# A change to a kernel

A Trainium2 kernel in raw Bass. Each change is traced through the code before it is run; then its result is given, and at the end why.

## The inputs

From the reference program:

~~~python
D_MODEL = 1024
BATCH = 1
SEQ = 512
DEPTH = 1
SB_HEADS = 8
SB_HEAD_DIM = 64
SB_WIDTH = SB_HEADS * SB_HEAD_DIM
Q_BLOCK = 128
CONV_WIDTH = D_MODEL // 2
CONV_K = 3
MEM_LEN = 256
MEM_HEADS = 4
MEM_HEAD_DIM = D_MODEL // MEM_HEADS
FFN_HIDDEN = -(-8 * D_MODEL // (3 * 256)) * 256
EPS = 1e-6
IN_SPLITS = (SB_WIDTH, SB_WIDTH, SB_WIDTH, CONV_WIDTH, CONV_WIDTH, CONV_WIDTH, D_MODEL, D_MODEL)
IN_WIDTH = sum(IN_SPLITS)
GRID_W = 64
CTX_LEN = 256
N_MIXERS = 2
N_MOD = 6
NORM_EPS = 1e-6
NA_HEADS = 16
NA_HEAD_DIM = D_MODEL // NA_HEADS
NA_WIN_H = 8
NA_WIN_W = 16
HY_FILTER_WIDTH = 64
HY_EMB_DIM = 33
HY_BANDS = (HY_EMB_DIM - 1) // 2
HY_SHORT_WIDTH = 3
HY_DECAY_TARGET = 1e-2
HY_SHORT_DECAY_PCT = 0.3
HY_LONG_DECAY_PCT = 1.5
D_FF = 2816
FFN_CONV_WIDTH = 3
_drawn_inputs = setup_inputs
def setup_inputs(seed=0):
    out = dict(first_inputs(seed))
    for name, value in second_inputs(seed + 1).items():
        if name != "x":
            out[name + "_2"] = value
    return out
def setup_inputs(seed=0):
    import zlib
    import numpy as np
    out = dict(_drawn_inputs(seed))
    spreads = {}
    factors = {'norm_mem_q': 8.0,
     'norm_mem_kv': 7.546,
     'l0_norm1_2': 8.0,
     'l0_na_q_gain_2': 8.0,
     'l0_na_k_gain_2': 8.0,
     'l0_na_rpb_2': 8.0,
     'l0_ffn_conv_b_2': 29.532,
     'l0_norm2_2': 7.713}
    for name, (base, spread) in spreads.items():
        noise = np.random.default_rng([zlib.crc32(name.encode()), seed]).standard_normal(out[name].shape)
        drawn = base * np.exp(spread * noise) if base else spread * noise
        out[name] = __import__('jax').numpy.asarray(drawn.astype(out[name].dtype))
    for name, factor in factors.items():
        out[name] = (out[name] * factor).astype(out[name].dtype)
    return out
~~~

## The kernel

This version passes the check below. Parts that the changes do not touch are left out, as marked.

~~~python
import math
from contextlib import ExitStack
import numpy as np
import concourse.bass as bass
from concourse import mybir
F32 = mybir.dt.float32
F32R = mybir.dt.float32r
ACT = mybir.ActivationFunctionType
ALU = mybir.AluOpType
AX = mybir.AxisListType
P = 128
SEQ, MEM, CTX, D = 512, 256, 256, 1024
KT = D // P
# ... lines 14 to 18 left out
FH = FT // 2
# ... lines 20 to 23 left out
C_IDENT, C_TRI, C_ONES, C_MASK, C_ONE, C_EPS, C_HEADS, C_WIN = 0, 128, 256, 384, 512, 513, 514, 516
# ... lines 25 to 41 left out
        after = LAYERS[n + 1][2] if n + 1 < stop else 0
# ... lines 43 to 82 left out
def program(nc, t, consts, out):
    tab = layer_table()
    n_units = sum(x[1] for x in tab.values())
    ctx = ExitStack()
    with ctx:
        base = 16512
        taken = [0]
        def place(name, off, shape, dt=F32):
            return nc.alloc_sbuf_tensor_at(name, shape, dt, offset=base + 4 * off)
        xT = place("xT", 0, [P, KT, SEQ])
        raw = [place(f"w_raw{s}", 4096 + 2048 * s, [P, 2048]) for s in range(2)]
# ... lines 94 to 102 left out
        G = 26368
        ident = cst[:, C_IDENT:C_IDENT + P]
# ... lines 105 to 115 left out
        V_MIX, V_MQ, V_MKV, V_FFN, V_FIN, V_N1, V_N2, V_CONV, V_C, V_CC, V_QG, V_KG, V_CB = \
# ... lines 117 to 177 left out
        hn_std = place("hn_std", 25936 + 296, [P, 24])
        hn_rstd = place("hn_rstd", 25936 + 320, [P, 24])
        q_hi = place("q_hi", G + 0, [P, KT, SEQ], F32R)
        q_raw = place("q_raw", G + 4096, [P, KT, SEQ])
        q_lo = place("q_lo", G + 4096, [P, KT, SEQ], F32R)
        k_hi = place("k_hi", G + 8192, [P, KT, SEQ], F32R)
        k_raw = place("k_raw", G + 12288, [P, KT, SEQ])
        k_lo = place("k_lo", G + 12288, [P, KT, SEQ], F32R)
        kc_hi = place("kc_hi", G + 16384, [P, KT, CTX], F32R)
        kc_raw = place("kc_raw", G + 18432, [P, KT, CTX])
        kc_lo = place("kc_lo", G + 18432, [P, KT, CTX], F32R)
        hc_hi = place("hc_hi", G + 20480, [P, KT, CTX], F32R)
        hc_lo = place("hc_lo", G + 22528, [P, KT, CTX], F32R)
# ... lines 191 to 200 stand in the diff
        np_hi = place("np_hi", 23552, [P, 2, 512], F32R)
        np_lo = place("np_lo", G + 24320, [P, 2, 512], F32R)
        vp = [place(f"vp{b}", G + 20480 + 768 * b, [P, SEQ + CTX]) for b in range(2)]
# ... lines 204 to 216 left out
        ps = ctx.enter_context(nc.psum_tensor("ps", [P, 8, 512], F32))
        def bank(n, cols=512):
            return ps[:, n, 0:cols]
# ... lines 220 to 222 left out
        w_hi, w_lo, pe_done, evac = sem("w_hi"), sem("w_lo"), sem("pe_done"), sem("evac")
# ... lines 224 to 254 left out
        hn_sq, hn_ps, hn_sd, hn_rd, hn_x, hn_r, hn_t, hn_hi, hn_lo = (sem(n) for n in (
            "hn_sq", "hn_ps", "hn_sd", "hn_rd", "hn_x", "hn_r", "hn_t", "hn_hi", "hn_lo"))
# ... lines 257 to 265 left out
            "gs_zero", "gs_done", "gc_step", "gl_done", "gf_done", "ga_hi"))
        out_T, out_sb, out_dma = sem("out_T"), sem("out_sb"), sem("out_dma")
        def hstat(with_context):
# ... lines 269 to 278 stand in the diff
        span = [0, 8, 24, 32]
        def grid(x):
            return x.rearrange("p (r c) -> p r c", c=GRID_W)
        def strips(x):
# ... lines 283 to 288 stand in the diff
            x_rows = t["x"].rearrange("b (n p) d -> (b n) p d", p=P)
            for n in range(TT):
                sp.dma_start(xn[:, n, :], x_rows[n]).then_inc(x_in[n], 16)
            def load(u, s, parts):
                if not isinstance(u, int) or u >= 2:
                    sp.wait_ge(w_lo, u - 1)
                for dst, src in parts:
                    sp.dma_start(dst, src).then_inc(w_dma[s], 16)
            def weights(name):
                return t[name].rearrange("l (k p) n -> p (l k) n", p=P)
            def pair_layer(name, w, col0=0):
                b, n, _, _ = tab[name]
                def body(i, s, last):
                    dst = raw[s][:, :].rearrange("p (k n) -> p k n", n=256)
                    load(b + i, s, [(dst[:, 4 * g:4 * g + 4, :], w[:, 4 * g:4 * g + 4, at(i * 256 + col0, 256)])
                                    for g in range(2)])
                over(sp, n, b, body)
            def two_layer(name, w, col_a, col_b):
                b, n, _, _ = tab[name]
                def body(i, s, last):
                    dst = raw[s][:, :].rearrange("p (k n) -> p k n", n=256)
                    load(b + i, s, [(dst[:, :, 128 * g:128 * g + 128], w[:, :, at(i * 128 + c, 128)])
                                    for g, c in enumerate((col_a, col_b))])
                over(sp, n, b, body)
            def down_layer(name, w, k0):
                b, n, _, _ = tab[name]
                def body(i, s, last):
                    dst = raw[s][:, 0:FH * P].rearrange("p (k n) -> p k n", n=P)
# ... lines 317 to 327 left out
            for i in range(n):
                s = (b + i) % 2
                dst = raw[s][:, :].rearrange("p (k n) -> p k n", n=256)
# ... lines 331 to 342 left out
            for i in range(n):
                s = (b + i) % 2
                col = (1024, 0, 2048)[i // 4] + 256 * (i % 4)
                dst = raw[s][:, :].rearrange("p (k n) -> p k n", n=256)
# ... lines 347 to 359 left out
        def _(act):
            act.dma_start(cst[:, :], consts).then_inc(cst_in, 16)
            vec = [(rowsA, V_MIX, "norm_mix", 8), (rowsA, V_MQ, "norm_mem_q", 8), (rowsA, V_MKV, "norm_mem_kv", 8),
# ... lines 363 to 366 left out
            for rows, r0, name, n in vec:
                src = t[name]
                letters = "abc"[:len(src.shape)]
                flat = src if len(src.shape) == 1 else src.rearrange(f"{' '.join(letters)} -> ({' '.join(letters)})")
# ... lines 371 to 376 left out
            def split_w(u, s, size):
# ... lines 378 to 380 left out
                act.activation(whi[s][:, 0:size], raw[s][:, 0:size], ACT.Copy).then_inc(w_hi, 1)
            def next_split(name, i, s, last):
                b, _, size, after = tab[name]
                if not last or after:
                    split_w(b + i + 1, 1 - s, after if last else size)
            def norm_std(n):
                act.wait_ge(stat_ps, n + 1)
                act.activation(std, bank(7)[:, 0:4], ACT.Sqrt, bias=eps, scale=1.0 / D).then_inc(std_done, 1)
# ... lines 389 to 396 stand in the diff
            act.activation(cstr[:, :], cst[:, 0:512], ACT.Copy).then_inc(cstr_done, 1)
            for n in range(TT):
                act.wait_ge(x_in[n], 16)
# ... lines 400 to 404 left out
            for k in range(1, KT, 2):
                act.wait_ge(xT_ps, KT * (TT - 1) + k + 1)
                act.activation(xT[:, k, :], bank(k), ACT.Copy).then_inc(xT_act, 1)
            split_w(0, 0, 2048)
            high_parts(0)
            b, n, _, _ = tab["qk"]
            for i in range(n):
                s = (b + i) % 2
                next_split("qk", i, s, i == n - 1)
                act.wait_ge(pe_done, b + i + 1)
                for m in range(2):
                    act.activation(qk_hi[:, 2 * i + m, :], bank(2 * s + m), ACT.Copy,
                                   scale=SB_DIM ** -0.5 if i < 2 else 1.0).then_inc(split_hi, 1)
            b, n, _, _ = tab["v"]
            for i in range(n):
                next_split("v", i, (b + i) % 2, i == n - 1)
            b, n, _, _ = tab["conv_in"]
            for i in range(n):
# ... lines 423 to 425 left out
                act.activation(usb[:, i % 2, :], bank(2 * s), ACT.Copy).then_inc(usb_done, 1)
            b, n, _, _ = tab["conv_gate"]
            for i in range(n):
                next_split("conv_gate", i, (b + i) % 2, i == n - 1)
                for m in range(2):
                    act.wait_ge(ybf_done, 2 * i + m + 1)
                    act.activation(yb_hi[:, 2 * i + m, :], ybf[:, m, :], ACT.Copy).then_inc(yb_hi_done, 1)
            for n in range(TT):
                act.wait_ge(vt_ps, n + 1)
                act.activation(v_hi[:, n, :], bank(n), ACT.Copy).then_inc(vt_hi, 1)
# ... lines 436 to 446 left out
            def sb_out(a, half, last):
                act.wait_ge(pv_ps, 2 * a + half + 1)
                rows = slice(64 * half, 64 * half + 64)
                act.activation(qk_hi[rows, at(a), :], ps[rows, 6 + half:7 + half, :], ACT.Copy).then_inc(o_hi_done, 1)
# ... lines 451 to 467 left out
            for k in range(KT):
                act.wait_ge(mc_T, k + 1)
                act.activation(hm_hi[:, k, :], bank(k % 4, MEM), ACT.Copy, scale=vcol(V_MKV + k)).then_inc(mc_hi, 1)
            b, n, _, _ = tab["gates"]
            def gates(i, s, last):
                next_split("gates", i, s, last)
                act.wait_ge(evac, b + i + 1)
# ... lines 475 to 477 left out
            for i in range(n):
                next_split("branch", i, (b + i) % 2, i == n - 1)
                for m in range(2):
                    act.wait_ge(mg_done, 2 * i + m + 1)
                    act.activation(h_hi[:, 2 * i + m, :], mg[:, m, :], ACT.Copy).then_inc(mg_hi, 1)
            def squares(name, per):
                act.preload_act_table(ACT.Sqrt)
                b, n, _, _ = tab[name]
                def body(i, s, last):
                    next_split(name, i, s, last)
                    act.wait_ge(evac, b + i + 1)
# ... lines 489 to 493 left out
            b, n, _, _ = tab["mem_kv"]
            for i in range(n):
# ... lines 496 to 504 stand in the diff
                        act.activation(km_hi[:, 2 * i + m, :], bank(2 * s + m, MEM), ACT.Copy).then_inc(split_hi, 1)
            for n in range(4):
                act.wait_ge(vt_ps, TT + n + 1)
                act.activation(vm_hi[:, n // 2, 512 * (n % 2):512 * (n % 2) + 512], bank(n), ACT.Copy).then_inc(vt_hi, 1)
            b, n, _, _ = tab["mem_q"]
            for i in range(n):
                s = (b + i) % 2
                next_split("mem_q", i, s, i == n - 1)
                act.wait_ge(pe_done, b + i + 1)
                for m in range(2):
                    act.activation(qm_hi[:, 2 * i + m, :], bank(2 * s + m), ACT.Copy,
# ... lines 516 to 518 left out
            def mem_out(g):
                for m in range(2):
                    act.wait_ge(mo_ps, 2 * g + m + 1)
                    act.activation(h_hi[:, 2 * g + m, :], bank(6 + m), ACT.Copy).then_inc(mo_hi, 1)
            for g in range(MEM_HEADS):
# ... lines 524 to 531 left out
                act.activation(pt_hi[:, :, :], ps[:, 4:6, :], ACT.Copy).then_inc(mp_hi, 1)
# ... lines 533 to 535 left out
            def up(name, count):
                b, n, _, _ = tab[name]
                def body(i, s, last):
                    next_split(name, i, s, last)
# ... lines 540 to 542 left out
                    act.activation(a_hi[:, at(i), :], af[:, at(s), :], ACT.Copy).then_inc(a_hi_done, 1)
# ... lines 544 to 546 left out
            over(act, n, b, lambda i, s, last: next_split("down0", i, s, last))
            up("up1", FH)
            squares("down1", 1)
# ... lines 550 to 555 stand in the diff
                    act.wait_ge(x_acc, (KT + 1) * 3 + k)
                act.activation(sq[:, k % 2, :], xT[:, k, :], ACT.Square).then_inc(x_sq, 1)
            def high_parts_shifted(n, shift, tb):
# ... lines 559 to 562 left out
            norm_std(3)
            high_parts_shifted(3, 0, tb3)
            def head_squares(src, j, src_c=None):
# ... lines 566 to 592 stand in the diff
                act.wait_ge(ns_max, g + 1)
                act.activation(sc[:, tau, 0:256], sc[:, tau, 0:256], ACT.Exp, bias=na_nmax[:, tau:tau + 1],
                               accum_out=na_den[:, 2 * tau:2 * tau + 1])
                act.activation(sc[:, tau, 256:512], ps[:, tau, 256:512], ACT.Exp, bias=na_nmax[:, tau:tau + 1],
                               accum_out=na_den[:, 2 * tau + 1:2 * tau + 2]).then_inc(ns_exp, 1)
            def na_v(buf, r, count):
                act.wait_ge(nv_ps, count)
                cols = 512 if r < 2 else 256
                act.activation(vt_h[buf][:, 4 * r:4 * r + cols // P, :].rearrange("p c n -> p (c n)"), bank(7, cols),
                               ACT.Copy).then_inc(nv_hi, 1)
            def na_out(a, half, count):
                act.wait_ge(no_ps, count)
                rows = slice(64 * half, 64 * half + 64)
                act.activation(q_hi[rows, at(a), :].rearrange("p o (r t c) -> p (o t) r c", t=4, c=16),
                               bank(6)[0:64, :].rearrange("p (t r c) -> p t r c", t=4, r=8), ACT.Copy).then_inc(no_hi, 1)
            def na_pair(a, buf, first=False, last=False):
                for st in range(8):
# ... lines 610 to 613 left out
                    act.activation(np_hi[:, st % 2, :], bank(4 + st % 2), ACT.Copy).then_inc(np_h, 1)
# ... lines 615 to 633 left out
            def up_conv(name, count):
                b, n, _, _ = tab[name]
                def body(i, s, last):
                    next_split(name, i, s, last)
                    act.wait_ge(pe_done, b + i + 1)
                    act.activation(gs[:, at(s), 1:1 + SEQ], ps[:, 2 * s + 1:2 * s + 2, :], ACT.Copy).then_inc(gs_done, 1)
# ... lines 640 to 642 left out
                    act.activation(a_hi[:, at(i), :], gf[:, at(s), :], ACT.Copy).then_inc(ga_hi, 1)
# ... lines 644 to 646 left out
            over(act, n, b, lambda i, s, last: next_split("ndown0", i, s, last))
            up_conv("nup1", FH)
            b, n, _, _ = tab["ndown1"]
            over(act, n, b, lambda i, s, last: next_split("ndown1", i, s, last))
        @block.vector
        def _(dve):
            v = nc.vector
            def split_w(u, s, size):
                dve.wait_ge(w_hi, u + 1)
                v.tensor_tensor(wlo[s][:, 0:size], raw[s][:, 0:size], whi[s][:, 0:size].bitcast(F32),
                                ALU.subtract).then_inc(w_lo, 1)
            def next_split(name, i, s, last):
                b, _, size, after = tab[name]
                if not last or after:
# ... lines 661 to 678 stand in the diff
            def norm_spread(n):
                dve.wait_ge(r_ps, n + 2)
            dve.wait_ge(vec_T, 1)
# ... lines 682 to 695 left out
            norm_apply(0, V_MIX)
            b, n, _, _ = tab["qk"]
            for i in range(n):
                s = (b + i) % 2
                next_split("qk", i, s, i == n - 1)
                for m in range(2):
                    j = 2 * i + m
                    dve.wait_ge(split_hi, j + 1)
                    last = v.scalar_tensor_tensor(qk_lo[:, j, :], bank(2 * s + m), SB_DIM ** -0.5 if i < 2 else 1.0,
                                                  qk_hi[:, j, :].bitcast(F32), ALU.mult, ALU.subtract)
                last.then_inc(evac, 1)
            b, n, _, _ = tab["v"]
            for i in range(n):
# ... lines 709 to 711 left out
                v.tensor_copy(vraw[:, 2 * i:2 * i + 2, :], ps[:, 2 * s:2 * s + 2, :]).then_inc(evac, 1)
            b, n, _, _ = tab["conv_in"]
            dve.wait_ge(cu_zero, 1)
            for i in range(n):
# ... lines 716 to 721 left out
                v.tensor_tensor(c[:, 2:2 + SEQ], bank(2 * s + 1), usb[:, i % 2, :], ALU.mult).then_inc(evac, 1)
                dve.wait_ge(evac, b + i + 1)
                v.tensor_scalar(cv[:, i, :], c[:, 2:2 + SEQ], vcol(V_CONV + 8 + i), None, ALU.mult).then_inc(conv_step, 1)
                for tap in (1, 0):
                    dve.wait_ge(conv_step, 3 * i + 2 - tap)
                    v.scalar_tensor_tensor(cv[:, i, :], c[:, tap:tap + SEQ], vcol(V_CONV + 4 * tap + i), cv[:, i, :],
                                           ALU.mult, ALU.add).then_inc(conv_step, 1)
            dve.wait_ge(conv_step, 12)
            b, n, _, _ = tab["conv_gate"]
            for i in range(n):
# ... lines 732 to 734 left out
                if i:
                    dve.wait_ge(evac, b + i)
# ... lines 737 to 742 left out
                last.then_inc(evac, 1)
            for n in range(TT):
                dve.wait_ge(vt_hi, n + 1)
                low(v_lo[:, n, :], bank(n), v_hi[:, n, :]).then_inc(vt_lo, 1)
            def sb(a, half, last):
# ... lines 748 to 754 left out
                low(sb_lo[half][:, :], sbS[half][:, :], sb_hi[half][:, :]).then_inc(sp_lo, 1)
# ... lines 756 to 758 left out
                low(sb_lo[half][:, :], sbT[half][:, :], sb_hi[half][:, :]).then_inc(wt_lo, 1)
                dve.wait_ge(o_hi_done, g)
                rows = slice(64 * half, 64 * half + 64)
                low(qk_lo[rows, at(a), :], ps[rows, 6 + half:7 + half, :], qk_hi[rows, at(a), :]).then_inc(o_lo_done, 1)
# ... lines 763 to 766 left out
            for n in range(4):
                v.tensor_scalar(mn[:, n, :], mn[:, n, :], rstd0[:, 4 + n:5 + n], None, ALU.mult).then_inc(mc_scaled, 1)
# ... lines 769 to 774 left out
            def gates(i, s, last):
                next_split("gates", i, s, last)
                dve.wait_ge(pe_done, b + i + 1)
                v.tensor_copy(sig[:, :, at(i), :], ps[:, 2 * s:2 * s + 2, :].rearrange("p b (o n) -> p b o n", o=1)).then_inc(evac, 1)
# ... lines 779 to 781 left out
            for i in range(n):
# ... lines 783 to 785 left out
                if i:
                    dve.wait_ge(evac, b + i)
# ... lines 788 to 796 left out
                for m in range(2):
                    j = 2 * i + m
                    dve.wait_ge(mg_hi, j + 1)
                    last = low(h_lo[:, j, :], mg[:, m, :], h_hi[:, j, :])
                last.then_inc(evac, 1)
            def update(name, per, norm=None, gate=None):
                b, n, _, _ = tab[name]
                def body(i, s, last):
                    next_split(name, i, s, last)
                    dve.wait_ge(pe_done, b + i + 1)
                    for m in range(per):
                        x = xT[:, at(i * per + m), :]
                        y = ps[:, 2 * s + m:2 * s + m + 1, :]
                        if gate is None:
                            r = v.tensor_tensor(x, x, y, ALU.add)
                        else:
                            r = v.scalar_tensor_tensor(x, y, modv[:, at(i * per + (gate + m))], x, ALU.mult, ALU.add)
                    r.then_inc(evac, 1)
                    for m in range(0 if norm is None else per):
# ... lines 816 to 818 left out
                if norm is not None:
# ... lines 820 to 823 left out
            for i in range(n):
                s = (b + i) % 2
                if i == 2:
# ... lines 827 to 834 stand in the diff
                        dve.wait_ge(split_hi, 8 + j + 1)
                        last = low(km_lo[:, j, :], bank(2 * s + m, MEM), km_hi[:, j, :])
                    last.then_inc(evac, 1)
                else:
                    dve.wait_ge(pe_done, b + i + 1)
                    v.tensor_copy(vmraw[:, 2 * i - 8:2 * i - 6, :], ps[:, 2 * s:2 * s + 2, 0:MEM]).then_inc(evac, 1)
            for n in range(4):
                dve.wait_ge(vt_hi, TT + n + 1)
                low(vm_lo[:, n // 2, 512 * (n % 2):512 * (n % 2) + 512], bank(n),
                    vm_hi[:, n // 2, 512 * (n % 2):512 * (n % 2) + 512]).then_inc(vt_lo, 1)
            b, n, _, _ = tab["mem_q"]
            for i in range(n):
                s = (b + i) % 2
                next_split("mem_q", i, s, i == n - 1)
                for m in range(2):
                    j = 2 * i + m
                    dve.wait_ge(split_hi, 16 + j + 1)
                    last = v.scalar_tensor_tensor(qm_lo[:, j, :], bank(2 * s + m), MEM_DIM ** -0.5,
                                                  qm_hi[:, j, :].bitcast(F32), ALU.mult, ALU.subtract)
                last.then_inc(evac, 1)
# ... lines 855 to 861 left out
            def mem_out(g):
                for m in range(2):
                    dve.wait_ge(mo_hi, 2 * g + m + 1)
                    low(h_lo[:, 2 * g + m, :], bank(6 + m), h_hi[:, 2 * g + m, :]).then_inc(mo_lo, 1)
            mem_max(0)
            for g in range(MEM_HEADS):
# ... lines 868 to 871 left out
                for n in range(TT):
                    v.tensor_scalar(em[:, g % 2, n, :], em[:, g % 2, n, :],
                                    rden[:, 4 * (g % 2) + n:4 * (g % 2) + n + 1], None, ALU.mult).then_inc(ms_norm, 1)
# ... lines 875 to 879 left out
                low(pt_lo[:, :, :], ps[:, 4:6, :], pt_hi[:, :, :]).then_inc(mp_lo, 1)
# ... lines 881 to 885 left out
            def up(name, count):
                b, n, _, _ = tab[name]
                def body(i, s, last):
                    next_split(name, i, s, last)
                    dve.wait_ge(silu_done, count + i + 1)
                    v.tensor_tensor(af[:, at(s), :], ps[:, 2 * s + 1:2 * s + 2, :], sg[:, at(s), :], ALU.mult).then_inc(af_done, 1)
                    dve.wait_ge(a_hi_done, count + i + 1)
                    low(a_lo[:, at(i), :], af[:, at(s), :], a_hi[:, at(i), :]).then_inc(evac, 1)
# ... lines 894 to 900 left out
            v.tensor_scalar(qgain, vcol(V_QG), NA_DIM ** -0.5, None, ALU.mult).then_inc(mod_sb, 1)
            dve.wait_ge(mod_sb, 3)
            for o, scale, gain in ((gain1, 8, V_N1), (gain2, 32, V_N2), (gain1c, 56, V_N1)):
                v.scalar_tensor_tensor(o, modv[:, scale:scale + 8], 1.0, vecA[:, gain:gain + 8], ALU.add, ALU.mult).then_inc(mod_vec, 1)
            dve.wait_ge(mod_vec, 3)
            for k in range(KT):
                v.tensor_scalar(ctxT[:, k, :], ctxT[:, k, :], gain1c[:, k:k + 1], modv[:, 48 + k:49 + k],
                                ALU.mult, ALU.add).then_inc(hc_t, 1)
# ... lines 909 to 911 left out
            low(hc_lo[:, :, :], ctxT[:, :, :], hc_hi[:, :, :]).then_inc(hc_l, 1)
# ... lines 913 to 918 left out
            for k in range(KT):
                v.scalar_tensor_tensor(xT[:, k, :], xT[:, k, :], vcol(V_FIN + k), bank(6), ALU.mult, ALU.mult).then_inc(xfin, 1)
                if k:
# ... lines 922 to 927 stand in the diff
                    dve.wait_ge(hhi, KT * n + k + 1)
                    v.scalar_tensor_tensor(h_lo[:, k, :], tb[k % 2][:, :], modv[:, shift + k:shift + k + 1],
                                           h_hi[:, k, :].bitcast(F32), ALU.add, ALU.subtract).then_inc(hlo, 1)
                for k in range(KT):
                    if k >= 2:
                        dve.wait_ge(hlo, KT * n + k - 1)
                    v.scalar_tensor_tensor(tb[k % 2][:, :], xT[:, k, :], gain[:, k:k + 1], bank(6),
                                           ALU.mult, ALU.mult).then_inc(ht, 1)
                    if k:
# ... lines 937 to 976 stand in the diff
                j = 2 * (i % 4)
                if i >= 8:
                    if i == 8:
                        dve.wait_ge(hn_lo, 20)
# ... lines 981 to 983 left out
                    v.tensor_copy(v_out[:, :, SEQ:SEQ + CTX], c_bank).then_inc(evac, 1)
                elif i < 4:
                    v.tensor_copy(k_raw[:, j:j + 2, :], x_banks)
                    v.tensor_copy(kc_raw[:, j:j + 2, :], c_bank).then_inc(evac, 1)
                else:
                    v.tensor_copy(q_raw[:, j:j + 2, :], x_banks).then_inc(evac, 1)
# ... lines 990 to 995 left out
            def na_v(buf, r, count):
                dve.wait_ge(nv_hi, count)
                cols = 512 if r < 2 else 256
                low(vt_l[buf][:, 4 * r:4 * r + cols // P, :].rearrange("p c n -> p (c n)"), bank(7, cols),
# ... lines 1000 to 1007 left out
            def na_pair(a, buf, first=False, last=False):
                for st in range(8):
# ... lines 1010 to 1016 left out
                    low(np_lo[:, st % 2, :], bank(4 + st % 2), np_hi[:, st % 2, :]).then_inc(np_l, 1)
# ... lines 1018 to 1022 left out
            def na_max_step_in(a, st, b):
# ... lines 1024 to 1035 left out
                v.scalar_tensor_tensor(na_nmax[:, tau:tau + 1], na_max[:, tau:tau + 1], -1.0, na_nmax_c[:, tau:tau + 1],
                                       ALU.mult, ALU.min).then_inc(ns_max, 1)
# ... lines 1038 to 1059 left out
            def up_conv(name, count):
                b, n, _, _ = tab[name]
                def body(i, s, last):
# ... lines 1063 to 1066 left out
                    v.tensor_scalar(c, g[:, :, 0:SEQ], vecB[:, at(i + (V_CW + count))], None, ALU.mult).then_inc(gc_step, 1)
                    for tap in (1, 2):
                        dve.wait_ge(gc_step, 3 * i + (3 * count + tap))
                        v.scalar_tensor_tensor(c, g[:, :, tap:tap + SEQ], vecB[:, at(i + (V_CW + count + FT * tap))], c,
                                               ALU.mult, ALU.add).then_inc(gc_step, 1)
                    dve.wait_ge(gl_done, i + (count + 1))
                    v.tensor_tensor(gf[:, at(s), :], ps[:, 2 * s:2 * s + 1, :], gl[:, at(s), :], ALU.mult).then_inc(gf_done, 1)
                    dve.wait_ge(ga_hi, i + (count + 1))
                    low(a_lo[:, at(i), :], gf[:, at(s), :], a_hi[:, at(i), :]).then_inc(evac, 1)
# ... lines 1076 to 1084 left out
        def _(pe):
# ... lines 1086 to 1090 left out
            def unit(u):
                pe.wait_ge(w_lo, u + 1)
                if not isinstance(u, int) or u >= 2:
                    pe.wait_ge(evac, u - 1)
# ... lines 1095 to 1120 left out
            def down_layer(name, source):
                b, n, _, _ = tab[name]
                def body(i, s, last, follow=False):
                    unit(b + i)
                    for k in range(FH):
                        if follow:
                            pe.wait_ge(evac, tab[source][0] + k + 1)
# ... lines 1128 to 1154 left out
            nc.tensor.transpose(bank(0)[:, 0:NA_ROWS], rowsA[0:NA_ROWS, :], ident[0:NA_ROWS, 0:NA_ROWS]).then_inc(vec_T, 1)
            nc.tensor.transpose(bank(1)[:, 0:NB_ROWS], rowsB[0:NB_ROWS, :], ident[0:NB_ROWS, 0:NB_ROWS]).then_inc(vec_T, 1)
            pe.wait_ge(vec_sb, 2)
            for n in range(TT):
                pe.wait_ge(x_in[n], 16)
                for k in range(KT):
                    nc.tensor.transpose(bank(k)[:, n * P:n * P + P], xn[:, n, k * P:k * P + P], ident).then_inc(xT_ps, 1)
# ... lines 1162 to 1172 left out
            pe.wait_ge(evac, b + n)
# ... lines 1174 to 1248 left out
            pair_layer("mix", h_hi, h_lo, arrive=lambda k: pe.wait_ge(evac, tab["branch"][0] + k // 2 + 1))
# ... lines 1250 to 1256 left out
            pe.wait_ge(evac, b + n)
# ... lines 1258 to 1265 left out
            pe.wait_ge(evac, b + n)
# ... lines 1267 to 1308 left out
            def context_part(u, s):
                unit(u)
                for m in range(2):
                    for k in range(KT):
                        w = slice(256 * k + 128 * m, 256 * k + 128 * m + 128)
                        last = product(bank(4 + s)[:, 256 * m:256 * m + 256], whi[s][:, w], wlo[s][:, w],
                                       hc_hi[:, k, :], hc_lo[:, k, :], k == 0, k == KT - 1)
                return last
            b = tab["na_qkv"][0]
            pe.wait_ge(hc_l, 1)
            context_part(b, b % 2)
            norm_stats(3, 36)
            norm_spread(3)
            context_part(b + 1, (b + 1) % 2)
            def head_stats(job):
                ctx_too = job["hi_c"] is not None
                pe.wait_ge(hn_sq, hn_sq_count(job))
                pairs_of = cst[:, C_HEADS:C_HEADS + 2]
                for m in range(2):
                    for q in range(TT):
                        last = mm(bank(6)[:, 8 * m + 2 * q:8 * m + 2 * q + 2], hsq[:, m, q * P:q * P + P], pairs_of,
                                  start=True, stop=True)
                for m in range(2 if ctx_too else 0):
                    for q in range(2):
                        last = mm(bank(6)[:, 16 + 4 * m + 2 * q:18 + 4 * m + 2 * q], hsqc[:, m, q * P:q * P + P], pairs_of,
                                  start=True, stop=True)
# ... lines 1335 to 1356 stand in the diff
                    for m in range(2):
# ... lines 1358 to 1366 stand in the diff
            pe.wait_ge(evac, b + n)
            def na_scores(g):
                head, tau = divmod(g, 4)
# ... lines 1370 to 1372 left out
                q = [x[rows, a, P * tau:P * tau + P] for x in (q_hi, q_lo)]
                k = [grid(x[rows, a, :])[:, :, span[tau]:span[tau] + 32] for x in (k_hi, k_lo)]
                c = [x[rows, a, :] for x in (kc_hi, kc_lo)]
                product(bank(tau, 256), q[0], q[1], k[0], k[1], True, True)
                product(ps[:, tau, 256:512], q[0], q[1], c[0], c[1], True, True).then_inc(ns_ps, 1)
            def na_transpose(g):
# ... lines 1379 to 1381 left out
                for c in range(4):
                    last = nc.tensor.transpose(bank(4 + g % 2)[:, c * P:c * P + P], sc[:, g % 4, c * P:c * P + P], ident)
# ... lines 1384 to 1398 left out
            def na_v(a, r):
# ... lines 1400 to 1403 left out
                for x in range(4 if r < 2 else 2):
                    if r < 2:
                        tau, c = 2 * r + x // 2, x % 2
                        src = vw[:, tau, 4 * c:4 * c + 4, :].rearrange("p r c -> p (r c)")
                    else:
                        src = vp[a % 2][:, SEQ + x * P:SEQ + x * P + P]
# ... lines 1410 to 1425 left out
            pair_layer("na_o", q_hi, q_lo, arrive=lambda k: pe.wait_ge(no_lo, 2 * k + 2))
# ... lines 1427 to 1432 left out
            pe.wait_ge(evac, n_units)
# ... lines 1434 to 1440 left out
        def _(pool):
# ... lines 1442 to 1460 left out
            def mod_sum(acc, step, b, vec, col):
                pool.tensor_tensor(mod_tmp[:, :, :], mod_raw[b][:, :, :],
                                   silu_c[:, vec:vec + 8].rearrange("p (k o) -> p k o", o=1).to_broadcast([P, KT, 256]),
                                   ALU.mult).then_inc(mod_step, 1)
# ... lines 1465 to 1497 left out
            for i in range(4):
                pool.wait_ge(evac, b + 8 + i + 1)
# ... lines 1500 to 1522 left out
            def normalise(g):
                pool.wait_ge(ns_rden, g + 1)
                pool.tensor_tensor(sc[:, g % 4, :], sc[:, g % 4, :], na_rden[:, g % 4:g % 4 + 1].to_broadcast([P, 512]),
                                   ALU.mult).then_inc(ns_norm, 1)
# ... lines 1527 to 1563 left out
~~~

## The check

Each version is built for the chip and then run in the instruction-level simulator with its race detector on. The run must end, and the outputs must be finite and agree with the reference within bounds. A version can fail by a data race, a semaphore race, a deadlock, NaN or inf, wrong values, a read of memory that it has not written, or a refusal by the build. The simulator fills memory that was never written with NaN and refuses most reads of bytes that still belong to an earlier tile.

## Change 1, to the kernel above

~~~diff
--- before.py
+++ after.py
@@ -191,10 +191,8 @@
         v_out = place("v_out", G + 24576, [P, 2, SEQ + CTX])
         hsq = place("hsq", G + 24576, [P, 2, SEQ])
         hsqc = place("hsqc", G + 25600, [P, 2, CTX])
-        rexp = place("rexp", G + 26112, [P, 8, 64])
+        rexp = [place("rexp0", G + 26112, [P, 8, 64]), place("rexp1", G + 25600, [P, 8, 64])]
         vw = place("vw", G + 25344, [P, TT, 8, 32])
-        tbk = place("tbk", G + 0, [P, 3, SEQ])
-        tbq = place("tbq", G + 25600, [P, 1, SEQ])
         vt_h = [place(f"vt_h{b}", 16384 + 1280 * b, [P, 10, P], F32R) for b in range(2)]
         vt_l = [place(f"vt_l{b}", 18944 + 1280 * b, [P, 10, P], F32R) for b in range(2)]
         sc = place("sc", 21504, [P, 4, 512])
@@ -269,10 +267,10 @@
             return bank(6)[:, 0:24 if with_context else 16]
         def head_jobs(i):
             if 1 <= i <= 4:
-                return [dict(j=i - 1, raw=k_raw, hi=k_hi, lo=k_lo, tmp=tbk, raw_c=kc_raw, hi_c=kc_hi, lo_c=kc_lo,
+                return [dict(j=i - 1, raw=k_raw, hi=k_hi, lo=k_lo, tmp=None, raw_c=kc_raw, hi_c=kc_hi, lo_c=kc_lo,
                              unit=i - 1, round=3 * (i - 1))]
             if 5 <= i <= 8:
-                return [dict(j=i - 5, raw=q_raw, hi=q_hi, lo=q_lo, tmp=tbq, raw_c=None, hi_c=None, lo_c=None,
+                return [dict(j=i - 5, raw=q_raw, hi=q_hi, lo=q_lo, tmp=hsq, raw_c=None, hi_c=None, lo_c=None,
                              unit=i - 1, round=12 + 2 * (i - 5))]
             return []
         NA_V_STEPS = (3, 5, 6)
@@ -283,6 +281,16 @@
             return x.rearrange("p (t r c) -> p t r c", t=TT, c=16)
         def strips_of_rows(x):
             return x.rearrange("p (r t c) -> p t r c", t=TT, c=16)
+        def head_tiles(job, m):
+            j = job["j"]
+            if m == 2:
+                return tuple(job[x][:, 2 * j:2 * j + 2, :] for x in ("raw_c", "hi_c", "lo_c"))
+            full, high, low = (job[x][:, 2 * j + m, :] for x in ("raw", "hi", "lo"))
+            if job["tmp"] is None:
+                return full, high, low
+            return strips_of_rows(job["tmp"][:, m, :]), strips(high), strips(low)
+        def head_bank(i, m):
+            return 7 if m != 1 else 4 + (tab["na_qkv"][0] + i + 1) % 2
         block = ctx.enter_context(nc.Block())
         @block.sync
         def _(sp):
@@ -389,8 +397,8 @@
             def norm_high(n):
                 norm_std(n)
                 high_parts(n + 1)
-            def high_parts(n):
-                for k in range(KT):
+            def high_parts(n, ks=range(KT)):
+                for k in ks:
                     act.wait_ge(ht, KT * n + k + 1)
                     act.activation(h_hi[:, k, :], tb[k % 2][:, :], ACT.Copy).then_inc(hhi, 1)
             act.wait_ge(cst_in, 16)
@@ -496,9 +504,9 @@
                 s = (b + i) % 2
                 if i == 1:
                     norm_std(0)
-                if i == 4:
-                    high_parts(1)
                 next_split("mem_kv", i, s, i == n - 1)
+                if i >= 4:
+                    high_parts(1, range(2 * i - 8, 2 * i - 6))
                 if i < 4:
                     act.wait_ge(pe_done, b + i + 1)
                     for m in range(2):
@@ -550,6 +558,7 @@
             norm_std(2)
             act.wait_ge(hc_t, KT)
             act.activation(hc_hi[:, :, :], ctxT[:, :, :], ACT.Copy).then_inc(hc_h, 1)
+            next_split("na_qkv", 0, tab["na_qkv"][0] % 2, False)
             for k in range(KT):
                 act.wait_ge(xfin, k + 1)
                 if k >= 2:
@@ -566,27 +575,25 @@
                 act.activation(hsq[:, :, :], src[:, 2 * j:2 * j + 2, :], ACT.Square).then_inc(hn_sq, 1)
                 if src_c is not None:
                     act.activation(hsqc[:, :, :], src_c[:, 2 * j:2 * j + 2, :], ACT.Square).then_inc(hn_sq, 1)
-            def head_norm(j, hi, tmp, hi_c, n_unit, n_round):
-                act.wait_ge(hn_ps, n_unit + 1)
-                act.activation(hn_std[:, 0:24 if hi_c is not None else 16], hstat(hi_c is not None),
+            def head_norm(job):
+                ctx_too = job["hi_c"] is not None
+                act.wait_ge(hn_ps, job["unit"] + 1)
+                act.activation(hn_std[:, 0:24 if ctx_too else 16], hstat(ctx_too),
                                ACT.Sqrt, bias=eps, scale=1.0 / NA_DIM).then_inc(hn_sd, 1)
-                for m in range(3 if hi_c is not None else 2):
-                    act.wait_ge(hn_t, n_round + m + 1)
-                    if m < 2:
-                        dst, src = hi[:, 2 * j + m, :], tmp[:, m if hi_c is not None else 0, :]
-                        if hi_c is None:
-                            dst, src = strips(dst), strips_of_rows(src)
-                        act.activation(dst, src, ACT.Copy).then_inc(hn_hi, 1)
-                    else:
-                        act.activation(hi_c[:, 2 * j:2 * j + 2, :], tmp[:, m, :].rearrange("p (a n) -> p a n", a=2),
-                                       ACT.Copy).then_inc(hn_hi, 1)
+                for m in range(3 if ctx_too else 2):
+                    full, high, _ = head_tiles(job, m)
+                    act.wait_ge(hn_t, job["round"] + m + 1)
+                    act.activation(high, full, ACT.Copy).then_inc(hn_hi, 1)
             b, n, _, _ = tab["na_qkv"]
             for i in range(n):
                 s = (b + i) % 2
-                next_split("na_qkv", i, s, i == n - 1)
+                if i:
+                    next_split("na_qkv", i, s, i == n - 1)
                 for job in head_jobs(i):
+                    if job["round"]:
+                        act.wait_ge(hn_lo, job["round"])
                     head_squares(job["raw"], job["j"], job["raw_c"])
-                    head_norm(job["j"], job["hi"], job["tmp"], job["hi_c"], job["unit"], job["round"])
+                    head_norm(job)
                 if i < 8:
                     act.wait_ge(evac, b + i + 1)
             def na_exp(g, tau):
@@ -661,18 +668,18 @@
                     split_w(b + i + 1, 1 - s, after if last else size)
             def low(out, full, high):
                 return v.tensor_tensor(out, full, high.bitcast(F32), ALU.subtract)
-            def norm_apply(n, gain):
+            def norm_apply(n, gain, ks=range(KT)):
                 def lo(k):
                     dve.wait_ge(hhi, KT * n + k + 1)
                     low(h_lo[:, k, :], tb[k % 2][:, :], h_hi[:, k, :]).then_inc(hlo, 1)
-                for k in range(KT):
+                for k in ks:
                     if k >= 2:
                         dve.wait_ge(hlo, KT * n + k - 1)
                     v.scalar_tensor_tensor(tb[k % 2][:, :], xT[:, k, :], vcol(gain + k), bank(6),
                                            ALU.mult, ALU.mult).then_inc(ht, 1)
-                    if k:
+                    if k > ks[0]:
                         lo(k - 1)
-                lo(KT - 1)
+                lo(ks[-1])
             def norm_rstd(n):
                 dve.wait_ge(std_done, n + 1)
                 v.reciprocal(rstd, std).then_inc(rstd_done, 1)
@@ -827,8 +834,9 @@
                     norm_rstd(0)
                 if i == 4:
                     norm_spread(0)
-                    norm_apply(1, V_MQ)
                 next_split("mem_kv", i, s, i == n - 1)
+                if i >= 4:
+                    norm_apply(1, V_MQ, range(2 * i - 8, 2 * i - 6))
                 if i < 4:
                     for m in range(2):
                         j = 2 * i + m
@@ -922,6 +930,7 @@
                     take_squares(k - 1)
             take_squares(KT - 1)
             norm_rstd(3)
+            next_split("na_qkv", 0, tab["na_qkv"][0] % 2, False)
             norm_spread(3)
             def norm_apply_shifted(n, gain, shift, tb):
                 def lo(k):
@@ -937,40 +946,51 @@
                         lo(k - 1)
                 lo(KT - 1)
             norm_apply_shifted(3, gain1, 0, tb3)
-            def head_norm(job):
+            def head_norm(i, job):
                 cols = 24 if job["hi_c"] is not None else 16
                 dve.wait_ge(hn_sd, job["unit"] + 1)
                 v.reciprocal(hn_rstd[:, 0:cols], hn_std[:, 0:cols]).then_inc(hn_rd, 1)
                 gain = qgain if job["hi_c"] is None else vcol(V_KG)
                 j = job["j"]
                 dve.wait_ge(hn_rd, job["unit"] + 1)
-                for m in range(3 if job["hi_c"] is not None else 2):
-                    v.tensor_copy(rexp[:, :, :], hn_rstd[:, 8 * m:8 * m + 8].rearrange("p (h o) -> p h o", o=1)
+                j, r, n = job["j"], job["round"], 3 if job["hi_c"] is not None else 2
+                def expand(m):
+                    v.tensor_copy(rexp[m % 2][:, :, :], hn_rstd[:, 8 * m:8 * m + 8].rearrange("p (h o) -> p h o", o=1)
                                   .to_broadcast([P, 8, 64])).then_inc(hn_x, 1)
-                    dve.wait_ge(hn_r, job["round"] + m + 1)
-                    if job["round"] + m:
-                        dve.wait_ge(hn_lo, job["round"] + m)
-                    slot = m if job["hi_c"] is not None else 0
-                    if m < 2:
-                        v.scalar_tensor_tensor(job["tmp"][:, slot, :], job["raw"][:, 2 * j + m, :], gain, bank(7),
-                                               ALU.mult, ALU.mult).then_inc(hn_t, 1)
-                        dve.wait_ge(hn_hi, job["round"] + m + 1)
-                        dst, src, high = job["lo"][:, 2 * j + m, :], job["tmp"][:, slot, :], job["hi"][:, 2 * j + m, :]
-                        if job["hi_c"] is None:
-                            dst, src, high = strips(dst), strips_of_rows(src), strips(high)
-                        low(dst, src, high).then_inc(hn_lo, 1)
+                def apply(m):
+                    dve.wait_ge(hn_r, r + m + 1)
+                    y = bank(head_bank(i, m))
+                    if m == 2:
+                        x = job["raw_c"][:, 2 * j:2 * j + 2, :]
+                        y, out = y.rearrange("p (a n) -> p a n", a=2), x
                     else:
-                        tmp = job["tmp"][:, m, :].rearrange("p (a n) -> p a n", a=2)
-                        v.scalar_tensor_tensor(tmp, job["raw_c"][:, 2 * j:2 * j + 2, :], gain,
-                                               bank(7).rearrange("p (a n) -> p a n", a=2), ALU.mult, ALU.mult).then_inc(hn_t, 1)
-                        dve.wait_ge(hn_hi, job["round"] + m + 1)
-                        low(job["lo_c"][:, 2 * j:2 * j + 2, :], tmp, job["hi_c"][:, 2 * j:2 * j + 2, :]).then_inc(hn_lo, 1)
+                        x = job["raw"][:, 2 * j + m, :]
+                        out = x if job["tmp"] is None else job["tmp"][:, m, :]
+                    v.scalar_tensor_tensor(out, x, gain, y, ALU.mult, ALU.mult).then_inc(hn_t, 1)
+                def lower(m):
+                    full, high, lo = head_tiles(job, m)
+                    dve.wait_ge(hn_hi, r + m + 1)
+                    low(lo, full, high).then_inc(hn_lo, 1)
+                expand(0)
+                expand(1)
+                if n == 3:
+                    dve.wait_ge(hn_r, r + 1)
+                    expand(2)
+                apply(0)
+                apply(1)
+                lower(0)
+                if n == 3:
+                    apply(2)
+                lower(1)
+                if n == 3:
+                    lower(2)
             b, n, _, _ = tab["na_qkv"]
             for i in range(n):
                 s = (b + i) % 2
-                next_split("na_qkv", i, s, i == n - 1)
+                if i:
+                    next_split("na_qkv", i, s, i == n - 1)
                 for job in head_jobs(i):
-                    head_norm(job)
+                    head_norm(i, job)
                 dve.wait_ge(pe_done, b + i + 1)
                 x_banks = ps[:, 2 * s:2 * s + 2, :]
                 c_bank = bank(4 + s).rearrange("p (a n) -> p a n", a=2)
@@ -1335,22 +1355,22 @@
                 last.then_inc(hn_ps, 1)
             def hn_sq_count(job):
                 return 2 * (job["unit"] + 1) if job["unit"] < 4 else 8 + job["unit"] - 3
-            def head_spread(job, m):
+            def head_spread(i, job, m):
                 r = job["round"] + m
                 pe.wait_ge(hn_x, r + 1)
-                if r:
-                    pe.wait_ge(hn_lo, r)
+                if m == 2:
+                    pe.wait_ge(hn_t, r - 1)
+                if m == 1:
+                    pe.wait_ge(evac, tab["na_qkv"][0] + i)
                 for q in range(TT):
-                    last = nc.tensor.transpose(bank(7)[:, q * P:q * P + P],
-                                               rexp[:, 2 * q:2 * q + 2, :].rearrange("p h n -> p (h n)"), ident)
+                    last = nc.tensor.transpose(bank(head_bank(i, m))[:, q * P:q * P + P],
+                                               rexp[m % 2][:, 2 * q:2 * q + 2, :].rearrange("p h n -> p (h n)"), ident)
                 last.then_inc(hn_r, 1)
             b, n, _, _ = tab["na_qkv"]
             for i in range(n):
                 s = (b + i) % 2
                 unit(b + i)
                 job = (head_jobs(i) or [None])[0]
-                between = [] if job is None else [lambda: head_stats(job)] + [
-                    (lambda m=m: head_spread(job, m)) for m in range(3 if job["hi_c"] is not None else 2)]
                 for k in range(KT):
                     if i == 0:
                         pe.wait_ge(hlo, 3 * KT + k + 1)
@@ -1358,9 +1378,16 @@
                         w = slice(256 * k + 128 * m, 256 * k + 128 * m + 128)
                         last = product(bank(2 * s + m), whi[s][:, w], wlo[s][:, w], h_hi[:, k, :], h_lo[:, k, :],
                                        k == 0, k == KT - 1)
-                    if k % 2 and between:
-                        between.pop(0)()
-                if i in (2, 3) or i >= 8:
+                    if job and k == 3:
+                        head_stats(job)
+                    if job and k == 6:
+                        head_spread(i, job, 0)
+                        head_spread(i, job, 1)
+                if i in (2, 3):
+                    last = context_part(b + i, s)
+                if job and job["hi_c"] is not None:
+                    head_spread(i, job, 2)
+                if i >= 8:
                     last = context_part(b + i, s)
                 last.then_inc(pe_done, 1)
             pe.wait_ge(hn_lo, 20)
~~~

### Trace

**Step 1. The hunks in order.**
- Placement: `rexp` becomes two buffers, `rexp0` at G+26112 and `rexp1` at G+25600. `tbk` and `tbq` are gone.
- `head_jobs`: k jobs get `tmp=None` (in place), q jobs get `tmp=hsq`.
- New `head_tiles` and `head_bank`: m=0 and m=2 use bank 7, m=1 uses bank 4 or 5.
- `high_parts` and `norm_apply` take a range `ks`. `mem_kv` spreads norm 1 over i=4..7.
- ACT and DVE: `next_split("na_qkv", 0, ...)` moves ahead. Semaphores `w_hi`, `w_lo`.
- ACT `head_norm(job)`; a new wait on `hn_lo` comes before `head_squares`.
- DVE `head_norm` becomes expand/apply/lower stages.
- PE `head_spread` gets new waits and banks. Its calls move to k==6 and to after the products.

**Step 2. The `ks` ranges.** For i=4,5,6,7 the range is (0,1), (2,3), (4,5), (6,7). With n=1 and k=2, DVE waits `hlo` >= 9, and `lo(0)` and `lo(1)` have by then raised it to 10. `if k > ks[0]` gives lo(0) inside the loop and `lo(ks[-1])` gives lo(1), so all eight happen once and in order. ACT splits weights before `high_parts`, and DVE splits before `norm_apply`, so neither waits on a later action of the other. Bank 6 must hold the spread until i=7; the PE lines of that section are left out.

**Step 3. The earlier split.** ACT emits the high split of unit b+1 before its squares. DVE waits `w_hi` >= b+2 after `norm_rstd(3)`. SP's load of unit b+1 needs only `w_lo` >= b, which is older. `if i:` skips the second copy, so the counts stay whole. The buffer waits inside ACT's `split_w` are left out, but they are keyed on u and do not change.

**Step 4. Does `rexp1` collide with `hsqc`?** Both cover G+25600..26112. `expand(1)` follows `hn_sd`, which follows `hn_ps`, and that is raised after PE has read `hsqc`. The next `hsqc` write follows `act.wait_ge(hn_lo, job["round"])`. Every lower follows an apply that waited for `hn_r`, so the transposes have read `rexp1`. Closed. `v_out` (G+24576..26112) is written from i=8 after `hn_lo` >= 20. Rounds are 4×3 + 4×2 = 20, so this closes as well.

**Step 5. In-place k and `hsq` as tmp.** `k_raw` and `k_lo` share G+12288. `apply(m)` writes `k_raw`, ACT reads it after `hn_t`, and `lower(m)` writes `k_lo` after `hn_hi`, at the same elements as it reads. For q, `hsq` is overwritten only after `hn_sd`, hence after the PE statistics. `q_raw` row 2j+m is consumed by `apply(m)`, whose `hn_t` leads through ACT to the `hn_hi` that `lower(m)` awaits. The strips write to `q_lo` is therefore safe.

**Step 6. `rexp0` and bank 7 inside a k job.** At round 0, `expand(2)` waits `hn_r` >= 1, so `rexp0` has been read. `head_spread` m=2 has r=2: `hn_x` >= 3 and `pe.wait_ge(hn_t, r - 1)` gives `hn_t` >= 1, so `apply(0)` has read bank 7. The next job's m=0 spread comes after `head_stats`, which needs `hn_sq`, which ACT issues only after `hn_lo` >= 3. Bank 7 is ordered.

**Step 7. Can these waits form a cycle?** At unit i, PE waits `evac` >= b+i for m=1. DVE raised this at iteration i-1 after `pe_done` >= b+i, already issued. DVE's `apply(2)` needs the m=2 spread, which PE issues after unit i's products and `context_part`. Those need `w_lo` >= b+i+1 from iteration i-1 and `evac` >= b+i-1. No cycle. `last.then_inc(pe_done, 1)` still belongs to the product, since `head_spread` has its own local `last`.

**Step 8. Bank 4 or 5 before the m=1 spread.** With s=(b+i)%2, context for unit i sits in bank 4+s and the m=1 spread in bank 4+(1-s). At i=1 that bank held unit 0's context, and `evac` >= b+1 shows it copied out. At i=2 it held unit 1's context, covered by `evac` >= b+2. At i=3 it is covered by `evac` >= b+3. The write side of the spread is ordered.

**Step 9. The same bank after the m=1 spread: who writes next, and has `apply(1)` read it?**
- The i=1 spread is in bank 4+b%2. PE's context at i=2 writes that bank, but `head_stats` at i=2 comes first and implies `hn_lo` >= 3. Ordered.
- The i=2 spread against i=3's context: the same argument, `hn_lo` >= 6.
- Spreads of i=3 to 7: the following unit carries a job, so its stats order them.
- The i=8 spread (q job, round 18) is in bank 4+(b+9)%2. PE's unit 9 has `head_jobs(9)` = [], so no `head_stats`, no `hn_x` and no `hn_sq` wait. Then `if i >= 8: last = context_part(b + i, s)` writes bank 4+(b+9)%2, the same bank.

**Step 10. Does any wait of unit 9 cover DVE's `apply(1)` of round 18?** `unit(b+9)` waits `w_lo` >= b+10 and `evac` >= b+8.
- `w_lo` = b+10 comes from DVE's `next_split` at i=8, which stands before `head_norm(8, job)`.
- `evac` = b+8 comes from DVE iteration 7.
- `context_part` calls `unit(u)` again with the same values.
- ACT's split at i=8 precedes its own job as well, so `w_hi` carries nothing about it.
- The first events after the read are `hn_t` 20, `hn_lo` 20 and `evac` b+9. PE waits for `evac` b+9 at unit 10 and for `hn_lo` 20 after the loop.

Nothing orders the DVE read `bank(head_bank(8, 1))` before the PE write in unit 9. The gap in time is long: unit 8's last products and context, then unit 9's sixteen `product` calls. That is timing, not a semaphore. The Trainium skill's PSUM page requires semaphore-guarding by bank and quadrant and says a PE write against a VectorE read raises a collision error. Both accesses cover all 128 partitions of the bank.

**Step 11. Is unit 8's own context affected?** It uses bank 4+b%2, last used by the i=7 spread, and unit 8's stats order that read through `hn_lo` >= 18. Bank 7 is next used after `pe.wait_ge(hn_lo, 20)`. Only unit 9 is open.

**Step 12. Weighing.** Values, space and waits appear sound, and simulated timing would probably give right numbers. The missing order at unit 9 holds on every run, because no wait chain exists. A race detector that follows semaphore order should report the PE context write against DVE's read of the spread in bank 4+(b+9)%2. The forecast is a data race on PSUM.

Verdict before the run: it fails with a data race (chance of passing: 12 in 100).

### Result

The version failed with a data race.

~~~text
PsumBankConflict: PSUM bank conflict (core 0): PE WRITE(ps) and the earlier DVE READ(ps) both use PSUM bank 5, partitions 0-31, and nothing orders them: the earlier instruction is DVE instruction #588 and engine PE is only synchronized with DVE instructions through #586.
Prior Instruction I-3305 : DVE TensorScalarPtr wait:S[hn_r]>=20 out=[dt.float32@hsq_132_set+512:[[1024, 128], [1, 512]]] in=[dt.float32@q_raw_121_set+3584:[[4096, 128], [1, 512]], dt.float32@small_62_set+160:[[432, 128], [1, 1]], dt.float32@ps_set+2560:[[4096, 128], [1, 512]]] op0=AluOpType.mult reverse0=False op1=AluOpType.mult reverse1=False apply_transpose=False is_tensor_scalar_addr=False is_scalar_tensor_tensor=True is_tensor_tensor_scan=False negate_second_output=False  update:S[hn_t]++1
Current Instruction I-8937 :  PE Matmult wait:S[evac]>=90 out=[dt.float32@ps_set+2560:[[4096, 128], [1, 256]]] in=[dt.float32r@hc_hi_129_set:[[2048, 128], [1, 256]], dt.float32r@w_hi1_53_set:[[2048, 128], [1, 128]]] start_tensor_calc=True stop_tensor_calc=False tile_size=(128, 128) tile_position=(0, 0) 
~~~

## Trying a fix

Steps 9 and 10 found this. Matmult I-8937 waits `evac` >= 90, so u is 91 and b is 82: unit 9's context in bank 5. DVE #588 is `apply(1)` of round 18, which waits `hn_r` >= 20 and raises `hn_t` to 20. PE needs that count before the write.

~~~diff
--- before.py
+++ after.py
@@ -1388,4 +1388,6 @@
                 if job and job["hi_c"] is not None:
                     head_spread(i, job, 2)
+                if i == 9:
+                    pe.wait_ge(hn_t, 20)
                 if i >= 8:
                     last = context_part(b + i, s)
~~~

The twentieth `hn_t` increment completes with DVE's bank 5 read, so the context write now follows it. Both spreads that `apply(1)` depends on were issued in unit 8, so the wait forms no cycle. Unit 10's context is covered by `evac` >= b+9, and earlier spreads by the next job's statistics. No count or space changes. The remaining risk is a fault after this point that the first one hid, such as one in the attention part or in the values. Chance of passing: 88 in 100.

The patched version passed the check.

The run confirms that ordering unit 9's context write after `apply(1)` is enough in the simulator; the patched version was not run on a chip. The patch cures the fault: the added `pe.wait_ge(hn_t, 20)` orders the write behind the read. It gives up only the freedom of unit 9's context to run before that read ends, and keeps the whole change. The printed code shows no other place to mend.

## Why change 1 failed

The deciding rule is the one on the PSUM page of the Trainium skill: accesses by two engines to one bank and quadrant need a semaphore between them. Before the change every head spread used bank 7 and contexts used 4 and 5, so no context could meet a head spread.

By that page the chip does not arbitrate: an overlap raises `PSUM_COLLISION` and can spoil the read, while a write that comes before the read replaces the spread values. Whether timing on a chip brings the two together is not run.

The trace in hindsight. The forecast before the first run was right, with the true cause in steps 9 and 10.

One slip, in step 10: "The first events after the read are `hn_t` 20, `hn_lo` 20 and `evac` b+9". `lower(0)` comes after `apply(1)` and raises `hn_lo` to 19 first. The finding stands, as PE's unit 9 waits for none of these.

Step 2 left bank 6 during `mem_kv` open, on left-out lines. The patched version keeps that code and passed, which settles it for the simulator only. The same pass supports steps 3 to 8 and 11, again for the simulator only.

To carry over. When a temporary moves into a PSUM bank that another loop stage uses in alternation, check each read of it against the next write to that bank by another engine. Look above all at an iteration that has no job, since the waits that came with the job are absent there.
